# A change to a kernel

A Trainium2 kernel in Tile for eight cores. Each change is traced through the code before it is run; then its result is given, and at the end why.

## The inputs

From the reference program:

~~~python
D_MODEL = 2048
BATCH = 1
SEQ = 512
DEPTH = 1
N_MIXERS = 2
GRID_W = 64
N_HEADS = 16
HEAD_DIM = D_MODEL // N_HEADS
WIN_H_MAX = 8
WIN_W = 16
CONV_WIDTH = 31
D_FF = 4 * D_MODEL
N_CONV_LAYERS = (DEPTH + N_MIXERS - 1) // N_MIXERS
N_NA_LAYERS = DEPTH // N_MIXERS
NORM_EPS = 1e-5
kernel_name = "hybrid_conformer_natten_encoder"
_drawn_inputs = setup_float32
def setup_float32(seed: int = 0) -> dict:
    key = jax.random.key(0)
    ks = jax.random.split(key, 24)
    def nrm(k, shape, scale):
        return jax.random.normal(k, shape, jnp.float32) * scale
    d = D_MODEL
    return {
        "x": nrm(ks[0], (BATCH, SEQ, d), 1.0),
        "norm_mix_g": 1.0 + nrm(ks[1], (DEPTH, d), 0.02),
        "norm_ffn_g": 1.0 + nrm(ks[2], (DEPTH, d), 0.02),
        "final_norm_g": 1.0 + nrm(ks[3], (d,), 0.02),
        "conv_w_pw1": nrm(ks[4], (N_CONV_LAYERS, d, 2 * d), d ** -0.5),
        "conv_b_pw1": nrm(ks[5], (N_CONV_LAYERS, 2 * d), 0.02),
        "conv_w_dw": nrm(ks[6], (N_CONV_LAYERS, CONV_WIDTH, d), CONV_WIDTH ** -0.5),
        "conv_b_dw": nrm(ks[7], (N_CONV_LAYERS, d), 0.02),
        "conv_ln_g": 1.0 + nrm(ks[8], (N_CONV_LAYERS, d), 0.02),
        "conv_ln_b": nrm(ks[9], (N_CONV_LAYERS, d), 0.02),
        "conv_w_pw2": nrm(ks[10], (N_CONV_LAYERS, d, d), d ** -0.5),
        "conv_b_pw2": nrm(ks[11], (N_CONV_LAYERS, d), 0.02),
        "na_w_qkv": nrm(ks[12], (N_NA_LAYERS, d, 3 * d), d ** -0.5),
        "na_b_qkv": nrm(ks[13], (N_NA_LAYERS, 3 * d), 0.02),
        "na_rpb": nrm(ks[14], (N_NA_LAYERS, N_HEADS, 2 * WIN_H_MAX - 1, 2 * WIN_W - 1), 0.1),
        "na_w_o": nrm(ks[15], (N_NA_LAYERS, d, d), d ** -0.5),
        "na_b_o": nrm(ks[16], (N_NA_LAYERS, d), 0.02),
        "ffn_w_up": nrm(ks[17], (DEPTH, d, D_FF), d ** -0.5),
        "ffn_w_down": nrm(ks[18], (DEPTH, D_FF, d), D_FF ** -0.5),
    }
def setup_float32(seed=0):
    import zlib
    import numpy as np
    out = dict(_drawn_inputs(seed))
    spreads = {}
    factors = {'norm_mix_g': 4.394,
     'norm_ffn_g': 3.32,
     'final_norm_g': 8.683,
     'conv_b_pw1': 4.394,
     'conv_ln_g': 4.199,
     'conv_ln_b': 4.88,
     'conv_b_pw2': 3.203,
     'conv_b_dw': 7.13}
    for name, (base, spread) in spreads.items():
        noise = np.random.default_rng([zlib.crc32(name.encode()), seed]).standard_normal(out[name].shape)
        drawn = base * np.exp(spread * noise) if base else spread * noise
        out[name] = __import__('jax').numpy.asarray(drawn.astype(out[name].dtype))
    for name, factor in factors.items():
        out[name] = (out[name] * factor).astype(out[name].dtype)
    return out
def setup_inputs():
    return {k: jnp.asarray(v).astype(jnp.bfloat16) for k, v in setup_float32(0).items()}
~~~

## The kernel

This version passes the check below.

~~~python
from contextlib import ExitStack
import concourse.bass as bass
from concourse import masks, mybir
BF = mybir.dt.bfloat16
F32 = mybir.dt.float32
I32 = mybir.dt.int32
ALU = mybir.AluOpType
ACT = mybir.ActivationFunctionType
ENG = mybir.EngineType
AX = mybir.AxisListType
R8 = ("core_a", "core_b", "hbm")
G8 = [list(range(8))]
T, D, FF = 512, 2048, 8192
EPS = 1e-5
MAGIC = float(0x5F3759DF)
LO, NT = (0, 240), (240, 272)
SBLK = ((0, 112), (0, 128, 144))
def input_shard_spec():
    return {
        "x": (None, None, R8),
        "norm_mix_g": (None, R8),
        "conv_w_dw": (None, None, R8),
        "conv_b_dw": (None, R8),
        "conv_ln_g": (None, R8),
        "conv_ln_b": (None, R8),
        "conv_w_pw2": (None, None, R8),
        "conv_b_pw2": (None, R8),
        "norm_ffn_g": (None, R8),
        "final_norm_g": (R8,),
        "ffn_w_up": (None, None, R8),
        "ffn_w_down": (None, None, R8),
    }
def kernel(tc, ins, outs):
    nc = tc.nc
    V, S, P, TE, SP = nc.vector, nc.scalar, nc.gpsimd, nc.tensor, nc.sync
    out = outs[0][0]
    x = ins["x"][0]
    sync_dep = mybir.DependencyInfo(mybir.DependencyClass.Sync, mybir.DependencyReason.DATA)
    def gate(dma, inst):
        tc.add_manual_dep(dma.ins, inst.ins.name, sync_dep, reason="paces a weights load")
    def rsqrt(pool, v, n, tag, scale=1.0, bias=0.0):
        hx = pool.tile([128, n], F32, name=f"hx_{tag}")
        y = pool.tile([128, n], F32, name=f"y_{tag}")
        t = pool.tile([128, n], F32, name=f"t_{tag}")
        if scale == 1.0 and bias == 0.0:
            z = v
        else:
            zt = pool.tile([128, n], F32, name=f"z_{tag}")
            z = zt[:]
            V.tensor_scalar(out=z, in0=v, scalar1=scale, scalar2=bias, op0=ALU.mult, op1=ALU.add)
        V.tensor_scalar(out=y[:].bitcast(I32), in0=z.bitcast(I32), scalar1=-0.5, scalar2=MAGIC, op0=ALU.mult, op1=ALU.add)
        V.tensor_scalar(out=hx[:], in0=v, scalar1=0.5 * scale, scalar2=0.5 * bias, op0=ALU.mult, op1=ALU.add)
        yb = pool.tile([128, n], BF, name=f"yb_{tag}")
        for o in (y, yb):
            V.tensor_tensor(out=t[:], in0=y[:], in1=y[:], op=ALU.mult)
            V.tensor_tensor(out=t[:], in0=t[:], in1=hx[:], op=ALU.mult)
            V.scalar_tensor_tensor(out=o[:], in0=t[:], scalar=1.5, in1=y[:], op0=ALU.subtract, op1=ALU.mult)
        return yb
    es = ExitStack()
    with es:
        per = es.enter_context(tc.sbuf_pool(name="per", bufs=1))
        wk = es.enter_context(tc.sbuf_pool(name="wk", bufs=2))
        psm = es.enter_context(tc.psum_pool(name="psm", bufs=4))
        pst = es.enter_context(tc.psum_pool(name="pst", bufs=2))
        psc = es.enter_context(tc.psum_pool(name="psc", bufs=2))
        up = [per.tile([128, 16, 256], BF, name=f"up{j}") for j in range(4)]
        dn = [per.tile([128, 8, 2, 256], BF, name=f"dn{j}") for j in range(4)]
        h_all = [[per.tile([128, 8, NT[h]], BF, name=f"ha{h}{c}") for c in range(2)] for h in range(2)]
        ss_all = per.tile([128, 8, 4], F32, name="ssa")
        hnat = per.tile([128, 4, 256], BF, name="hnat")
        r2sq = per.tile([128, 4], F32, name="r2sq")
        gfin = per.tile([128, 256], BF, name="gfin")
        ident = per.tile([128, 128], BF, name="ident")
        s_all = [None, [per.tile([128, 8, NT[1]], BF, name=f"sa1{c}") for c in range(2)]]
        st_all = [per.tile([128, 8, 2, 2 * len(SBLK[h])], F32, name=f"sta{h}") for h in range(2)]
        pw2 = per.tile([128, 16, 256], BF, name="pw2")
        xTr = per.tile([128, 2, 512], BF, name="xTr")
        xTbg = per.tile([128, 2, 512], BF, name="xTbg")
        hb = per.tile([128, 2, 512], BF, name="hb")
        ones1 = per.tile([128, 1], BF, name="ones1")
        prm = per.tile([128, 16], F32, name="prm")
        bg5 = per.tile([128, 2], F32, name="bg5")
        bpg = per.tile([128, 2], F32, name="bpg")
        y = [per.tile([128, 2, NT[h]], BF, name=f"y{h}") for h in range(2)]
        sq = [per.tile([128, 2, NT[h]], BF, name=f"sq{h}") for h in range(2)]
        early = tc.sbuf_pool(name="early", bufs=1)
        ep = early.__enter__()
        s_all[0] = [ep.tile([128, 8, NT[0]], BF, name=f"sa0{c}") for c in range(2)]
        xs = [ep.tile([128, 2, 256], BF, name=f"xs{h}") for h in range(2)]
        xT = [[ep.tile([128, 8, 256], BF, name=f"xT{h}{c}") for c in range(2)] for h in range(2)]
        xg = [[ep.tile([128, 256], BF, name=f"xg{h}{c}") for c in range(2)] for h in range(2)]
        ssx_all = ep.tile([128, 8, 4], F32, name="ssxa")
        rB = ep.tile([128, 512], F32, name="rB")
        w1 = [ep.tile([128, 8, 2, 256], BF, name=f"w1_{c}") for c in range(2)]
        MD = [ep.tile([128, 32, 64], BF, name=f"MD{c}") for c in range(4)]
        U = ep.tile([128, 2, 2, 272], BF, name="U")
        wz = ep.tile([128, 512], BF, name="wz")
        grow = ep.tile([2, 128], BF, name="grow")
        prows = ep.tile([16, 128], BF, name="prows")
        wrow = ep.tile([62, 2, 64], BF, name="wrow")
        gm = ep.tile([128, 2], F32, name="gm")
        man = tc.manual_schedule(engines={ENG.PE, ENG.DVE, ENG.Activation, ENG.SP, ENG.Pool})
        man.__enter__()
        SP.dma_start(out=xs[0][:], in_=x[0:256, :].rearrange("(b p) d -> p b d", p=128))
        pid = SP.partition_id()
        c0 = pid * 256
        S.dma_start(out=grow[:], in_=ins["norm_mix_g"][0].rearrange("(c f) -> c f", f=128))
        S.dma_start(out=xs[1][:], in_=x[256:512, :].rearrange("(b p) d -> p b d", p=128))
        masks.make_identity(nc, ident[:])
        wdv = ins["conv_w_dw"][0].rearrange("t (c j f) -> (t c) j f", c=2, j=2)
        def load_param(e, i):
            nm = ("conv_ln_g", "conv_ln_b", "conv_b_pw2", "norm_ffn_g")[i]
            e.dma_start(out=prows[4 + 2 * i:6 + 2 * i, :], in_=ins[nm][0].rearrange("(c f) -> c f", f=128))
        V.memset(wz[:], 0.0)
        warm = wk.tile([128, 1], F32, name="warm")
        V.memset(warm[:], 0.0)
        S.activation(warm[:], warm[:], ACT.Silu)
        V.memset(U[:], 0.0)
        Tt = ep.tile([128, 2, 2, 32], BF, name="Tt")
        V.memset(Tt[:], 0.0)
        V.memset(ones1[:], 1.0)
        i64 = ep.tile([128, 64], BF, name="i64")
        V.tensor_tensor(out=i64[:], in0=ident[:, 0:64], in1=ident[:, 64:128], op=ALU.add)
        w1v = ins["conv_w_pw1"][0].rearrange("(r c p) (g n) -> p c r g n", c=2, p=128, g=2)
        def load_w1(c, rr, g, after=None):
            d = SP.dma_start(out=w1[c][:, 4 * rr:4 * rr + 4, g, :], in_=w1v[:, c, 4 * rr:4 * rr + 4, g, bass.ds(c0, 256)])
            if after is not None:
                gate(d, after)
        load_w1(0, 0, 1)
        load_w1(0, 0, 0)
        b1 = ins["conv_b_pw1"][0].rearrange("(g n) -> g n", g=2)
        pw2v = ins["conv_w_pw2"][0].rearrange("(k p) n -> p k n", p=128)
        upv = ins["ffn_w_up"][0].rearrange("(k p) n -> p k n", p=128)
        dnv = ins["ffn_w_down"][0].rearrange("(r m p) n -> p r m n", p=128, m=8)
        pieces = []
        for q in range(4):
            ks = slice(4 * q, 4 * q + 4)
            pieces.append((pw2[:, ks, :], pw2v[:, ks, :]))
        for j in range(4):
            for q in range(4):
                ks = slice(4 * q, 4 * q + 4)
                pieces.append((up[j][:, ks, :], upv[:, ks, 256 * j:256 * j + 256]))
        for j in range(4):
            for m in range(2):
                for q in range(2):
                    rs = slice(4 * q, 4 * q + 4)
                    pieces.append((dn[j][:, rs, m, :], dnv[:, rs, 2 * j + m, :]))
        pieces.append((gfin[:], ins["final_norm_g"][:].unsqueeze(0).to_broadcast([128, 256])))
        def feed(after, n=1):
            for _ in range(min(n, len(pieces))):
                o, i = pieces.pop(0)
                gate(SP.dma_start(out=o, in_=i), after)
        pace = {"on": False, "cols": 0}
        def tick(inst, n):
            if pace["on"]:
                pace["cols"] += n
                if pace["cols"] >= 1400:
                    pace["cols"] = 0
                    feed(inst)
        b_a, b_g, ln_g, ln_b, b_p2, g_f = (prm[:, 2 * a:2 * a + 2] for a in range(6))
        b_dw = prm[:, 12:16]
        def warm_pe(n):
            wp = psc.tile([128, 512], F32, name="bc")
            for i in range(n):
                TE.matmul(wp[:], wz[:, 0:128], wz[:], start=(i == 0), stop=(i == n - 1))
        def mix_gain():
            pp = pst.tile([128, 2], BF, name="tr")
            TE.transpose(pp[:], grow[:], ident[0:2, 0:2])
            V.tensor_copy(gm[:], pp[:])
        def params():
            pp = pst.tile([128, 16], BF, name="tr")
            TE.transpose(pp[:], prows[:], ident[0:16, 0:16])
            S.copy(prm[:], pp[:])
            S.activation(bg5[:], pp[:, 2:4], ACT.Copy, scale=0.5)
        def taps():
            pw = psc.tile([64, 2, 62], F32, name="bc")
            for j in range(2):
                TE.matmul(pw[:, j, :], wrow[:, j, :], ident[0:62, 0:62], start=True, stop=True)
            for q in range(2):
                V.tensor_scalar(
                    out=Tt[64 * q:64 * q + 64, :, :, 1 - q:32 - q].rearrange("p c j t -> p j t c"),
                    in0=pw[:].rearrange("p j (t c) -> p j t c", c=2),
                    scalar1=0.5, scalar2=None, op0=ALU.mult)
        def tap_matrix(cj, e, lo=0, hi=32):
            e.tensor_tensor(
                out=MD[cj][:, lo:hi, :], in0=i64[:].unsqueeze(1).to_broadcast([128, hi - lo, 64]),
                in1=Tt[:, cj // 2, cj % 2, lo:hi].unsqueeze(2).to_broadcast([128, hi - lo, 64]), op=ALU.mult)
        def x_half(h, between=None):
            tp = pst.tile([128, 2, 256], BF, name="tr")
            for c in range(2):
                if c == 1 and between is not None:
                    between()
                for b in range(2):
                    TE.transpose(tp[:, c, 128 * b:128 * b + 128], xs[h][:, b, 128 * c:128 * c + 128], ident[:])
            return tp
        def x_half_out(h, tp):
            first = None
            for c in range(2):
                for t in ((0, 128), (128, 256)) if (h, c) == (0, 0) else ((0, 256),):
                    ts = slice(*t)
                    l = V.tensor_scalar(out=xg[h][c][:, ts], in0=tp[:, c, ts], scalar1=gm[:, c:c + 1], scalar2=None, op0=ALU.mult)
                    first = first or l
            S.copy(xTr[:, :, 256 * h:256 * h + 256], tp[:])
            return first
        def send(cc, sem, dst, src):
            inc = cc.remote_dma_broadcast_einops(dst, src, remote_sem=sem, repeat="R p f -> S p R f")
            cc.wait_inc(sem, inc, acquire=[dst])
        def x_stats(h):
            for b in range(2):
                scr = wk.tile([128, 256], BF, name="scr2", bufs=1)
                S.activation(scr[:], xs[h][:, b, :], ACT.Square, accum_out=ssx[:, 2 * h + b:2 * h + b + 1])
        def x_scale():
            v = wk.tile([128, 4], F32, name="xv")
            V.tensor_reduce(out=v[:], in_=ssx_all[:].rearrange("p r s -> p s r"), axis=AX.X, op=ALU.add)
            return rsqrt(wk, v[:], 4, "x", 1.0 / D, EPS)
        def x_scale_rows(r):
            bt = psc.tile([128, 512], F32, name="bc")
            for b in range(4):
                TE.matmul(bt[:, 128 * b:128 * b + 128], r[:, b:b + 1].to_broadcast([128, 128]), ident[:], start=True, stop=True)
            S.copy(rB[:], bt[:])
        def proj_mm(a, h, g, co, c, first, last, rr=None, ts=slice(0, 256)):
            ps = a[2 * co + 1 - g]
            for r in (range(8) if rr is None else range(4 * rr, 4 * rr + 4)):
                l = TE.matmul(ps[:, ts], w1[c][:, r, g, co * 128:co * 128 + 128], xT[h][c][:, r, ts],
                              start=(first and r == 0 and ts.start == 0), stop=(last and r == 7))
                tick(l, 256)
        def glu_gate(a, h, co):
            gp = a[2 * co]
            rb = rB[:, 256 * h:256 * h + 256]
            tg = wk.tile([128, 256], F32, name="tg")
            V.tensor_tensor(out=tg[:], in0=gp[:], in1=rb, op=ALU.mult)
            S.activation(tg[:], tg[:], ACT.Tanh, bias=bg5[:, co:co + 1], scale=0.5)
            return tg
        def glu_a(a, h, co):
            ap = a[2 * co + 1]
            rb = rB[:, 256 * h:256 * h + 256]
            ar = wk.tile([128, 256], F32, name="ar")
            V.tensor_tensor(out=ar[:], in0=ap[:], in1=rb, op=ALU.mult)
            V.tensor_scalar(out=ar[:], in0=ar[:], scalar1=b_a[:, co:co + 1], scalar2=None, op0=ALU.add)
            return ar
        def glu_u(ar, h, co, th, js=(0, 1)):
            i0 = 8 + h * 128
            for j in js:
                for q in range(2):
                    V.scalar_tensor_tensor(
                        out=U[64 * q:64 * q + 64, co, j, i0:i0 + 128], in0=th[64 * j:64 * j + 64, q:256:2], scalar=1.0,
                        in1=ar[64 * j:64 * j + 64, q:256:2], op0=ALU.add, op1=ALU.mult)
        def glu_out(a, h, co, th):
            glu_u(glu_a(a, h, co), h, co, th)
        def conv_mm(h, c):
            n = NT[h] // 2 + 1
            cv = [psm.tile([128, n], F32, name="mm"), psc.tile([128, n], F32, name="bc")]
            for j in range(2):
                cj = 2 * c + j
                for d in range(16):
                    o = LO[h] // 2 + d
                    last = TE.matmul(cv[j][:], MD[cj][:, 2 * d:2 * d + 2, :], U[:, c, j, o:o + n], start=(d == 0), stop=(d == 15))
                    tick(last, n)
            return cv
        def conv_out(h, c, cv):
            n = NT[h] // 2
            for j in range(2):
                js = slice(64 * j, 64 * j + 64)
                for p in range(2):
                    ps = slice(64 * p, 64 * p + 64)
                    o = y[h][js, c, p * n:p * n + n]
                    i = cv[j][ps, p:p + n]
                    b = b_dw[ps, 2 * c + j:2 * c + j + 1]
                    if j == 0:
                        V.tensor_scalar(out=o, in0=i, scalar1=b, scalar2=None, op0=ALU.add)
                    else:
                        S.activation(o, i, ACT.Identity, bias=b)
                V.tensor_tensor(out=sq[h][js, c, :], in0=y[h][js, c, :], in1=y[h][js, c, :], op=ALU.mult)
        def stats(h, cc, sem):
            nb = len(SBLK[h])
            sp_ = pst.tile([128, 2, 2 * nb], F32, name="tr")
            for c in range(2):
                for i, src in enumerate((y[h], sq[h])):
                    for b, t0 in enumerate(SBLK[h]):
                        l = TE.matmul(sp_[:, c, nb * i + b:nb * i + b + 1], src[:, c, t0:t0 + 128], ones1[:], start=True, stop=True)
            ss = wk.tile([128, 2, 2 * nb], F32, name=f"stl{h}")
            V.tensor_scalar(out=ss[:], in0=sp_[:], scalar1=1.0 / D, scalar2=None, op0=ALU.mult)
            inc = cc.remote_dma_broadcast_einops(st_all[h][:], ss[:], remote_sem=sem, repeat="R p c f -> S p R c f")
            cc.wait_inc(sem, inc, acquire=[st_all[h][:]])
            return l
        def ln_stats(h):
            nb = len(SBLK[h])
            e = wk.tile([128, 2 * nb], F32, name=f"lnE{h}")
            first = V.tensor_reduce(out=e[:], in_=st_all[h][:].rearrange("p r c s -> p s (r c)"), axis=AX.X, op=ALU.add)
            v = wk.tile([128, nb], F32, name=f"lnV{h}")
            V.tensor_tensor(out=v[:], in0=e[:, 0:nb], in1=e[:, 0:nb], op=ALU.mult)
            V.tensor_tensor(out=v[:], in0=e[:, nb:2 * nb], in1=v[:], op=ALU.subtract)
            V.tensor_scalar(out=v[:], in0=v[:], scalar1=0.0, scalar2=EPS, op0=ALU.max, op1=ALU.add)
            r = rsqrt(wk, v[:], nb, f"ln{h}")
            mr = wk.tile([128, nb], BF, name=f"lnM{h}")
            V.tensor_tensor(out=mr[:], in0=e[:, 0:nb], in1=r[:], op=ALU.mult)
            return r, mr
        def ln_apply(h, r, mr, cc, sems, between=None):
            bc = []
            for src in (r, mr):
                bt = psc.tile([128, 272], F32, name="bc")
                for b, t0 in enumerate(SBLK[h]):
                    k = max(0, 128 * b - t0)
                    TE.matmul(bt[:, t0 + k:t0 + 128], src[:, b:b + 1].to_broadcast([128, 128]), ident[:, k:128],
                              start=True, stop=True)
                bc.append(bt)
            for c in range(2):
                t1 = wk.tile([128, NT[h]], F32, name="t1")
                V.tensor_tensor(out=t1[:], in0=y[h][:, c, :], in1=bc[0][:, 0:NT[h]], op=ALU.mult)
                V.tensor_tensor(out=t1[:], in0=t1[:], in1=bc[1][:, 0:NT[h]], op=ALU.subtract)
                sl = wk.tile([128, NT[h]], BF, name="sl")
                S.activation(sl[:], t1[:], ACT.Silu, bias=ln_b[:, c:c + 1], scale=ln_g[:, c:c + 1])
                send(cc, sems[c], s_all[h][c][:], sl[:])
                if between is not None:
                    between(c)
        def pw2_mm(h):
            ps = [psm.tile([128, NT[h]], F32, name="mm") for _ in range(2)]
            for c in range(2):
                for m in range(2):
                    for r in range(8):
                        l = TE.matmul(ps[m][:], pw2[:, 2 * r + c, 128 * m:128 * m + 128], s_all[h][c][:, r, :],
                                      start=(c == 0 and r == 0), stop=(c == 1 and r == 7))
                        tick(l, NT[h])
                if c == 0:
                    pace["on"] = False
            return ps
        def pw2_out(h, ps, cc, sems):
            lo, hi = LO[h], LO[h] + NT[h]
            for m in range(2):
                hg = wk.tile([128, NT[h]], BF, name="hg")
                V.scalar_tensor_tensor(out=hg[:].rearrange("d (n p) -> d n p", p=2), in0=ps[m][:].rearrange("d (p n) -> d n p", p=2), scalar=g_f[:, m:m + 1], in1=xTbg[:, m, lo:hi].rearrange("d (n p) -> d n p", p=2),
                                       op0=ALU.mult, op1=ALU.add)
                send(cc, sems[m], h_all[h][m][:], hg[:])
            for m in range(2):
                V.scalar_tensor_tensor(out=hb[:, m, lo:hi].rearrange("d (n p) -> d n p", p=2), in0=ps[m][:].rearrange("d (p n) -> d n p", p=2), scalar=b_p2[:, m:m + 1], in1=xTr[:, m, lo:hi].rearrange("d (n p) -> d n p", p=2),
                                       op0=ALU.add, op1=ALU.add)
        def h_natural(b, ssl):
            tp = pst.tile([128, 256], BF, name="tr")
            for m in range(2):
                TE.transpose(tp[:, 128 * m:128 * m + 128], hb[:, m, 128 * b:128 * b + 128], ident[:])
            V.tensor_copy(hnat[:, b, :], tp[:])
            scr = wk.tile([128, 256], BF, name="scr2", bufs=1)
            S.activation(scr[:], tp[:], ACT.Square, accum_out=ssl[:, b:b + 1])
        def x_residual():
            V.tensor_tensor(out=bpg[:], in0=b_p2, in1=g_f, op=ALU.mult)
            for m in range(2):
                S.activation(xTbg[:, m, :], xTr[:, m, :], ACT.Identity, bias=bpg[:, m:m + 1], scale=g_f[:, m:m + 1])
        def up_mm(h, m, c, ps):
            for r in range(8):
                l = TE.matmul(ps[:], up[m // 2][:, 2 * r + c, 128 * (m % 2):128 * (m % 2) + 128], h_all[h][c][:, r, :],
                              start=(c == 0 and r == 0), stop=(c == 1 and r == 7))
            return l
        def up_out(h, ps):
            rl = wk.tile([128, NT[h]], BF, name="rl")
            S.activation(rl[:], ps[:], ACT.Relu)
            fs = wk.tile([128, NT[h]], BF, name="fs", bufs=4)
            V.tensor_tensor(out=fs[:], in0=rl[:], in1=rl[:], op=ALU.mult)
            return fs
        def up_tile(h):
            return psm.tile([128, NT[h]], F32, name="mm")
        ssx = wk.tile([128, 4], F32, name="ssx")
        with tc.collective(replica_groups=G8, sems=12, stream="a",
                           shared_outs=[t[:] for hh in xT for t in hh] + [t[:] for t in s_all[0] + h_all[0]]
                           + [t[:] for t in st_all] + [ssx_all[:]]) as cc:
            sm = cc.sems
            P.dma_start(out=wrow[:], in_=wdv)
            for i in range(2):
                load_param(P, i)
            warm_pe(4)
            tp0 = x_half(0, mix_gain)
            x_stats(0)
            load_param(S, 3)
            load_param(S, 2)
            S.dma_start(out=prows[12:16, :].rearrange("a (q f) -> a q f", q=2),
                        in_=ins["conv_b_dw"].rearrange("o (c f) -> (o c) f", f=64).unsqueeze(1).to_broadcast([4, 2, 64]))
            l = x_half_out(0, tp0)
            for rr, g in ((1, 1), (1, 0)):
                load_w1(0, rr, g, l)
            for g in range(2):
                SP.dma_start(out=prows[2 * g:2 * g + 2, :], in_=b1[g, bass.ds(c0, 256)].rearrange("(c f) -> c f", f=128))
            for rr in range(2):
                for g in (1, 0):
                    load_w1(1, rr, g)
            send(cc, sm[0], xT[0][0][:, :, 0:128], xg[0][0][:, 0:128])
            send(cc, sm[11], xT[0][0][:, :, 128:256], xg[0][0][:, 128:256])
            x_stats(1)
            send(cc, sm[2], ssx_all[:], ssx[:])
            send(cc, sm[1], xT[0][1][:], xg[0][1][:])
            tp1 = x_half(1)
            warm_pe(7)
            a = [psm.tile([128, 256], F32, name="mm") for _ in range(4)]
            c0_blocks = [(rr, blk) for rr in range(2) for blk in range(2)]
            def c0_block(rr, blk):
                for g in (1, 0):
                    for co in range(2):
                        proj_mm(a, 0, g, co, 0, True, False, rr, slice(128 * blk, 128 * blk + 128))
            c0_block(*c0_blocks[0])
            taps()
            tap_matrix(1, P)
            r = x_scale()
            x_half_out(1, tp1)
            tap_matrix(0, V)
            send(cc, sm[3], xT[1][0][:], xg[1][0][:])
            send(cc, sm[4], xT[1][1][:], xg[1][1][:])
            tap_matrix(2, P)
            tap_matrix(3, V, 0, 16)
            tap_matrix(3, P, 16, 32)
            for rr, blk in c0_blocks[1:]:
                c0_block(rr, blk)
            x_scale_rows(r)
            params()
            for co, rr, g in ((0, 0, 1), (1, 0, 1), (0, 0, 0), (0, 1, 1), (1, 0, 0), (0, 1, 0), (1, 1, 1), (1, 1, 0)):
                proj_mm(a, 0, g, co, 1, False, True, rr)
                pace["on"] = pace["on"] or (co, rr, g) == (0, 1, 0)
            g10 = pst.tile([128, 256], F32, name="tr")
            glu_out(a, 0, 0, glu_gate(a, 0, 0))
            a1 = [g10, None, None, None]
            pace["on"] = True
            proj_mm(a1, 1, 1, 0, 0, True, False)
            cv0 = conv_mm(0, 0)
            pace["on"] = False
            glu_out(a, 0, 1, glu_gate(a, 0, 1))
            conv_out(0, 0, cv0)
            cv1 = conv_mm(0, 1)
            conv_out(0, 1, cv1)
            a = [g10] + [psm.tile([128, 256], F32, name="mm") for _ in range(3)]
            proj_mm(a, 1, 1, 0, 1, False, True)
            stats(0, cc, sm[5])
            pace["on"], pace["cols"] = True, 1400
            x_residual()
            th = glu_gate(a, 1, 0)
            for c in range(2):
                proj_mm(a, 1, 0, 0, c, c == 0, c == 1)
            r, mr = ln_stats(0)
            proj_mm(a, 1, 1, 1, 0, True, False)
            proj_mm(a, 1, 1, 1, 1, False, True, 0)
            ar = glu_a(a, 1, 0)
            ln_apply(0, r, mr, cc, sm[6:8], lambda c: glu_u(ar, 1, 0, th, (c,)))
            proj_mm(a, 1, 1, 1, 1, False, True, 1)
            th = glu_gate(a, 1, 1)
            pace["on"] = False
            for c in range(2):
                proj_mm(a, 1, 0, 1, c, c == 0, c == 1)
            glu_out(a, 1, 1, th)
            cv0 = conv_mm(1, 0)
            conv_out(1, 0, cv0)
            pace["on"], pace["cols"] = True, 1400
            ps = pw2_mm(0)
            pw2_out(0, ps, cc, sm[8:10])
            pace["on"] = True
            cv1 = conv_mm(1, 1)
            conv_out(1, 1, cv1)
            pace["on"] = False
            ups = [up_tile(0), up_tile(0)]
            up_mm(0, 0, 0, ups[0])
            up_mm(0, 1, 0, ups[1])
            feed(stats(1, cc, sm[10]))
        early.__exit__(None, None, None)
        fpool = es.enter_context(tc.sbuf_pool(name="fpool", bufs=1))
        f = [fpool.tile([128, 8, 512], BF, name=f"f{m}") for m in range(8)]
        fin = [up[b][:].rearrange("p k n -> p (k n)")[:, 0:2064].bitcast(F32).rearrange("p (r f) -> p r f", r=8) for b in range(4)]
        with tc.collective(replica_groups=G8, sems=9, stream="b",
                           shared_outs=[t[:] for t in f] + [ss_all[:]]
                           + [t[:] for t in s_all[1] + h_all[1]]) as cc:
            sm = cc.sems
            fwait = [[] for _ in range(4)]
            def send_f(h, m, fs):
                dst = f[m][:, :, LO[h]:LO[h] + NT[h]]
                k = 0 if h == 0 else max(1, m - 4)
                fwait[k].append((cc.remote_dma_broadcast_einops(dst, fs[:], remote_sem=sm[k], repeat="R p f -> S p R f"), dst))
                if m in ((7,) if h == 0 else (5, 6, 7)):
                    cc.wait_inc(sm[k], sum(i for i, _ in fwait[k]), acquire=[d for _, d in fwait[k]])
            for m in range(8):
                if m < 2:
                    u = ups[m]
                else:
                    u = up_tile(0)
                    up_mm(0, m, 0, u)
                if m == 3:
                    ln_apply(1, r, mr, cc, sm[5:7])
                l = up_mm(0, m, 1, u)
                send_f(0, m, up_out(0, u))
                if m not in (0, 2, 3, 5):
                    feed(l, 1 + (m == 7))
                if m == 0:
                    r, mr = ln_stats(1)
                if m == 5:
                    ps = pw2_mm(1)
                    pw2_out(1, ps, cc, sm[7:9])
            ssl = wk.tile([128, 4], F32, name="ssl")
            ups = [up_tile(1), up_tile(1)]
            for m in range(2):
                up_mm(1, m, 0, ups[m])
            for m in range(8):
                if m < 2:
                    u = ups[m]
                else:
                    u = up_tile(1)
                    up_mm(1, m, 0, u)
                l = up_mm(1, m, 1, u)
                send_f(1, m, up_out(1, u))
                feed(l, 1 if m < 6 else len(pieces))
                if m < 4:
                    h_natural(m, ssl)
                if m == 3:
                    send(cc, sm[4], ss_all[:], ssl[:])
            V.tensor_reduce(out=r2sq[:], in_=ss_all[:].rearrange("p r s -> p s r"), axis=AX.X, op=ALU.add)
            V.tensor_scalar(out=r2sq[:], in0=r2sq[:], scalar1=1.0 / D, scalar2=EPS, op0=ALU.mult, op1=ALU.add)
            V.reciprocal(r2sq[:], r2sq[:])
        epst = wk.tile([128, 1], F32, name="epst")
        V.memset(epst[:], EPS)
        root = wk.tile([128, 1], F32, name="root")
        S.activation(root[:], epst[:], ACT.Sqrt)
        fin3 = up[3][:].rearrange("p k n -> p (k n)")[:, 0:2048].bitcast(F32).rearrange("p (r f) -> p r f", r=8)
        sf3 = per.tile([128, 8, 2], F32, name="sf3")
        with tc.collective(replica_groups=G8, sems=6, stream="a", shared_outs=fin[0:3] + [fin3, sf3[:]]) as cc:
            sm = cc.sems
            def inv_rms(ss):
                sf = wk.tile([128, 1], F32, name="sf")
                V.tensor_reduce(out=sf[:], in_=ss, axis=AX.X, op=ALU.add)
                rt = wk.tile([128, 1], F32, name="rt")
                S.activation(rt[:], sf[:], ACT.Sqrt, bias=epst[:, 0:1], scale=1.0 / D)
                rf = wk.tile([128, 1], F32, name="rf")
                V.reciprocal(rf[:], rt[:])
                return rf
            def down(ps, b, lo, hi, ms=range(8)):
                for m in ms:
                    for r in range(8):
                        TE.matmul(ps[:], f[m][:, r, 128 * b:128 * b + 128], dn[m // 2][:, r, m % 2, lo:hi],
                                  start=(m == 0 and r == 0), stop=(m == 7 and r == 7))
            d01 = [psm.tile([128, 256], F32, name="mm") for _ in range(2)]
            down(d01[0], 0, 0, 256, range(6))
            down(d01[1], 1, 0, 256, range(2))
            for b in range(3):
                if b < 2:
                    ps = d01[b]
                    down(ps, b, 0, 256, range(2 if b else 6, 8))
                else:
                    ps = psm.tile([128, 256], F32, name="mm")
                    down(ps, b, 0, 256)
                h2 = wk.tile([128, 256], F32, name="h2")
                V.scalar_tensor_tensor(out=h2[:], in0=ps[:], scalar=r2sq[:, b:b + 1], in1=hnat[:, b, :],
                                       op0=ALU.mult, op1=ALU.add)
                msg = wk.tile([128, 129], F32, name="msg")
                scr = wk.tile([128, 256], BF, name="scr2", bufs=1)
                S.activation(scr[:], h2[:], ACT.Square, accum_out=msg[:, 128:129])
                V.tensor_tensor(out=msg[:, 0:128].bitcast(BF), in0=h2[:], in1=gfin[:], op=ALU.mult)
                send(cc, sm[b], fin[b], msg[:])
                rf = inv_rms(fin[b][:, :, 128:129].rearrange("p r s -> p s r"))
                ot = wk.tile([128, 8, 256], BF, name="scr")
                ov = out[128 * b:128 * b + 128, :].rearrange("p (r f) -> p r f", r=8)
                for i in range(2):
                    rs = slice(4 * i, 4 * i + 4)
                    V.tensor_scalar(out=ot[:, rs], in0=fin[b][:, rs, 0:128].bitcast(BF), scalar1=rf[:, 0:1], scalar2=None, op0=ALU.mult)
                    SP.dma_start(out=ov[:, rs], in_=ot[:, rs])
            b = 3
            sq3 = wk.tile([128, 2], F32, name="sq3")
            for hf, (lo, hi) in enumerate(((0, 192), (192, 256))):
                n = hi - lo
                ps = psm.tile([128, n], F32, name="mm")
                down(ps, b, lo, hi)
                h2 = wk.tile([128, n], F32, name="h2")
                V.scalar_tensor_tensor(out=h2[:], in0=ps[:], scalar=r2sq[:, b:b + 1], in1=hnat[:, b, lo:hi],
                                       op0=ALU.mult, op1=ALU.add)
                scr = wk.tile([128, 256], BF, name="scr2", bufs=1)
                S.activation(scr[:, 0:n], h2[:], ACT.Square, accum_out=sq3[:, hf:hf + 1])
                msg = wk.tile([128, n // 2], F32, name="msg3")
                V.tensor_tensor(out=msg[:].bitcast(BF), in0=h2[:], in1=gfin[:, lo:hi], op=ALU.mult)
                if hf == 1:
                    send(cc, sm[5], sf3[:], sq3[:])
                send(cc, sm[3 + hf], fin3[:, :, lo // 2:hi // 2], msg[:])
            rf = inv_rms(sf3[:].rearrange("p r s -> p (r s)"))
            ot = wk.tile([128, 8, 256], BF, name="scr")
            ov = out[128 * b:128 * b + 128, :].rearrange("p (r f) -> p r f", r=8)
            for i in range(4):
                rs = slice(2 * i, 2 * i + 2)
                if i < 3:
                    V.tensor_scalar(out=ot[:, rs], in0=fin3[:, rs].bitcast(BF), scalar1=rf[:, 0:1], scalar2=None, op0=ALU.mult)
                    SP.dma_start(out=ov[:, rs], in_=ot[:, rs])
                else:
                    S.activation(ot[:, rs], fin3[:, rs].bitcast(BF), ACT.Copy, scale=rf[:, 0:1])
                    S.dma_start(out=ov[:, rs], in_=ot[:, rs])
        man.__exit__(None, None, None)
~~~

## The check

Each version is built for the chip and then run in the instruction-level simulator with its race detector on. The run must end, and the outputs must be finite and agree with the reference within bounds. A version can fail by a data race, a semaphore race, a deadlock, NaN or inf, wrong values, a read of memory that it has not written, or a refusal by the build. The simulator fills memory that was never written with NaN and refuses most reads of bytes that still belong to an earlier tile. Tile gives a tile its slot at its first write; tiles of one tag take their slots in the order in which the code first writes them, while other ready work may be reordered; a deadlock over slots is found when the kernel is built.

## Change 1, to the kernel above

~~~diff
--- before.py
+++ after.py
@@ -78,7 +78,7 @@
         xTbg = per.tile([128, 2, 512], BF, name="xTbg")
         hb = per.tile([128, 2, 512], BF, name="hb")
         ones1 = per.tile([128, 1], BF, name="ones1")
-        prm = per.tile([128, 16], F32, name="prm")
+        prm = per.tile([128, 24], F32, name="prm")
         bg5 = per.tile([128, 2], F32, name="bg5")
         bpg = per.tile([128, 2], F32, name="bpg")
         y = [per.tile([128, 2, NT[h]], BF, name=f"y{h}") for h in range(2)]
@@ -93,10 +93,17 @@
         rB = ep.tile([128, 512], F32, name="rB")
         w1 = [ep.tile([128, 8, 2, 256], BF, name=f"w1_{c}") for c in range(2)]
         MD = [ep.tile([128, 32, 64], BF, name=f"MD{c}") for c in range(4)]
-        U = ep.tile([128, 2, 2, 272], BF, name="U")
+        U = ep.tile([128, 2, 2, 136], BF, name="U")
+        Un = [ep.tile([128, 4, 72], BF, name=f"Un{c}") for c in range(2)]
+        U4 = [ep.tile([128, 4, 76], BF, name=f"U4{c}") for c in range(2)]
+        T4 = ep.tile([128, 2, 4, 36], BF, name="T4")
+        M4 = []
+        for i in range(8):
+            v = dn[1 + i // 3][:].rearrange("p r m n -> p (r m n)")
+            M4.append(v[:, 1152 * (i % 3):1152 * (i % 3) + 1152].rearrange("p (s f) -> p s f", f=32))
         wz = ep.tile([128, 512], BF, name="wz")
         grow = ep.tile([2, 128], BF, name="grow")
-        prows = ep.tile([16, 128], BF, name="prows")
+        prows = ep.tile([24, 128], BF, name="prows")
         wrow = ep.tile([62, 2, 64], BF, name="wrow")
         gm = ep.tile([128, 2], F32, name="gm")
         man = tc.manual_schedule(engines={ENG.PE, ENG.DVE, ENG.Activation, ENG.SP, ENG.Pool})
@@ -118,9 +125,14 @@
         V.memset(U[:], 0.0)
         Tt = ep.tile([128, 2, 2, 32], BF, name="Tt")
         V.memset(Tt[:], 0.0)
+        P.memset(T4[:], 0.0)
+        for c in range(2):
+            P.memset(U4[c][:], 0.0)
         V.memset(ones1[:], 1.0)
         i64 = ep.tile([128, 64], BF, name="i64")
         V.tensor_tensor(out=i64[:], in0=ident[:, 0:64], in1=ident[:, 64:128], op=ALU.add)
+        i32 = ep.tile([128, 32], BF, name="i32")
+        V.tensor_tensor(out=i32[:], in0=i64[:, 0:32], in1=i64[:, 32:64], op=ALU.add)
         w1v = ins["conv_w_pw1"][0].rearrange("(r c p) (g n) -> p c r g n", c=2, p=128, g=2)
         def load_w1(c, rr, g, after=None):
             d = SP.dma_start(out=w1[c][:, 4 * rr:4 * rr + 4, g, :], in_=w1v[:, c, 4 * rr:4 * rr + 4, g, bass.ds(c0, 256)])
@@ -154,11 +166,11 @@
         def tick(inst, n):
             if pace["on"]:
                 pace["cols"] += n
-                if pace["cols"] >= 1400:
+                if pace["cols"] >= 1200:
                     pace["cols"] = 0
                     feed(inst)
         b_a, b_g, ln_g, ln_b, b_p2, g_f = (prm[:, 2 * a:2 * a + 2] for a in range(6))
-        b_dw = prm[:, 12:16]
+        b_dw, b_dw4 = prm[:, 12:16], prm[:, 16:24]
         def warm_pe(n):
             wp = psc.tile([128, 512], F32, name="bc")
             for i in range(n):
@@ -168,8 +180,8 @@
             TE.transpose(pp[:], grow[:], ident[0:2, 0:2])
             V.tensor_copy(gm[:], pp[:])
         def params():
-            pp = pst.tile([128, 16], BF, name="tr")
-            TE.transpose(pp[:], prows[:], ident[0:16, 0:16])
+            pp = pst.tile([128, 24], BF, name="tr")
+            TE.transpose(pp[:], prows[:], ident[0:24, 0:24])
             S.copy(prm[:], pp[:])
             S.activation(bg5[:], pp[:, 2:4], ACT.Copy, scale=0.5)
         def taps():
@@ -181,6 +193,16 @@
                     out=Tt[64 * q:64 * q + 64, :, :, 1 - q:32 - q].rearrange("p c j t -> p j t c"),
                     in0=pw[:].rearrange("p j (t c) -> p j t c", c=2),
                     scalar1=0.5, scalar2=None, op0=ALU.mult)
+            pw = psc.tile([32, 4, 62], F32, name="bc")
+            for g in range(4):
+                TE.matmul(pw[:, g, :], wrow[:, g // 2, 32 * (g % 2):32 * (g % 2) + 32], ident[0:62, 0:62], start=True, stop=True)
+            for q in range(4):
+                S.activation(T4[32 * q:32 * q + 32, :, :, 4 - q:35 - q].rearrange("p c g t -> p g t c"),
+                             pw[:].rearrange("p g (t c) -> p g t c", c=2), ACT.Copy, scale=0.5)
+        def tap_matrix4(i, e):
+            e.tensor_tensor(
+                out=M4[i], in0=i32[:].unsqueeze(1).to_broadcast([128, 36, 32]),
+                in1=T4[:, i // 4, i % 4, :].unsqueeze(2).to_broadcast([128, 36, 32]), op=ALU.mult)
         def tap_matrix(cj, e, lo=0, hi=32):
             e.tensor_tensor(
                 out=MD[cj][:, lo:hi, :], in0=i64[:].unsqueeze(1).to_broadcast([128, hi - lo, 64]),
@@ -238,15 +260,49 @@
             V.tensor_tensor(out=ar[:], in0=ap[:], in1=rb, op=ALU.mult)
             V.tensor_scalar(out=ar[:], in0=ar[:], scalar1=b_a[:, co:co + 1], scalar2=None, op0=ALU.add)
             return ar
-        def glu_u(ar, h, co, th, js=(0, 1)):
-            i0 = 8 + h * 128
-            for j in js:
+        def glu_n(ar, co, th, lo, hi, k):
+            o = Un[co][:, :, k:k + (hi - lo) // 4].rearrange("p q i -> p i q")
+            V.scalar_tensor_tensor(out=o, in0=th[:, lo:hi].rearrange("p (i q) -> p i q", q=4), scalar=1.0,
+                                   in1=ar[:, lo:hi].rearrange("p (i q) -> p i q", q=4), op0=ALU.add, op1=ALU.mult)
+        def spread4(co, g):
+            for q in range(4):
+                V.tensor_copy(U4[co][32 * q:32 * q + 32, g, 0:72], Un[co][32 * g:32 * g + 32, q, :])
+        def glu_u(ar, co, th):
+            i0 = 8
+            for j in range(2):
                 for q in range(2):
                     V.scalar_tensor_tensor(
                         out=U[64 * q:64 * q + 64, co, j, i0:i0 + 128], in0=th[64 * j:64 * j + 64, q:256:2], scalar=1.0,
                         in1=ar[64 * j:64 * j + 64, q:256:2], op0=ALU.add, op1=ALU.mult)
-        def glu_out(a, h, co, th):
-            glu_u(glu_a(a, h, co), h, co, th)
+        def glu_out(a, co, th):
+            ar = glu_a(a, 0, co)
+            glu_u(ar, co, th)
+            glu_n(ar, co, th, 224, 256, 0)
+        def conv4_mm(c):
+            n = NT[1] // 4
+            cv = [psm.tile([128, 2, n], F32, name="mm"), psc.tile([128, 2, n], F32, name="bc")]
+            for g in range(4):
+                for d in range(9):
+                    l = TE.matmul(cv[g % 2][:, g // 2, :], M4[4 * c + g][:, 4 * d:4 * d + 4, :], U4[c][:, g, d:d + n],
+                                  start=(d == 0), stop=(d == 8))
+                    tick(l, n)
+            return cv
+        def conv4_out(c, cv):
+            n = NT[1] // 4
+            for g in range(4):
+                gs = slice(32 * g, 32 * g + 32)
+                for p in range(4):
+                    ps = slice(96 - 32 * p, 128 - 32 * p)
+                    o = y[1][gs, c, p * n:p * n + n]
+                    i = cv[g % 2][ps, g // 2, :]
+                    b = b_dw4[ps, 4 * c + g:4 * c + g + 1]
+                    if g % 2 == 0:
+                        V.tensor_scalar(out=o, in0=i, scalar1=b, scalar2=None, op0=ALU.add)
+                    else:
+                        S.activation(o, i, ACT.Identity, bias=b)
+                if g % 2:
+                    gs = slice(32 * g - 32, 32 * g + 32)
+                    V.tensor_tensor(out=sq[1][gs, c, :], in0=y[1][gs, c, :], in1=y[1][gs, c, :], op=ALU.mult)
         def conv_mm(h, c):
             n = NT[h] // 2 + 1
             cv = [psm.tile([128, n], F32, name="mm"), psc.tile([128, n], F32, name="bc")]
@@ -328,11 +384,11 @@
             lo, hi = LO[h], LO[h] + NT[h]
             for m in range(2):
                 hg = wk.tile([128, NT[h]], BF, name="hg")
-                V.scalar_tensor_tensor(out=hg[:].rearrange("d (n p) -> d n p", p=2), in0=ps[m][:].rearrange("d (p n) -> d n p", p=2), scalar=g_f[:, m:m + 1], in1=xTbg[:, m, lo:hi].rearrange("d (n p) -> d n p", p=2),
+                V.scalar_tensor_tensor(out=hg[:].rearrange("d (n p) -> d n p", p=2 + 2 * h), in0=ps[m][:].rearrange("d (p n) -> d n p", p=2 + 2 * h), scalar=g_f[:, m:m + 1], in1=xTbg[:, m, lo:hi].rearrange("d (n p) -> d n p", p=2 + 2 * h),
                                        op0=ALU.mult, op1=ALU.add)
                 send(cc, sems[m], h_all[h][m][:], hg[:])
             for m in range(2):
-                V.scalar_tensor_tensor(out=hb[:, m, lo:hi].rearrange("d (n p) -> d n p", p=2), in0=ps[m][:].rearrange("d (p n) -> d n p", p=2), scalar=b_p2[:, m:m + 1], in1=xTr[:, m, lo:hi].rearrange("d (n p) -> d n p", p=2),
+                V.scalar_tensor_tensor(out=hb[:, m, lo:hi].rearrange("d (n p) -> d n p", p=2 + 2 * h), in0=ps[m][:].rearrange("d (p n) -> d n p", p=2 + 2 * h), scalar=b_p2[:, m:m + 1], in1=xTr[:, m, lo:hi].rearrange("d (n p) -> d n p", p=2 + 2 * h),
                                        op0=ALU.add, op1=ALU.add)
         def h_natural(b, ssl):
             tp = pst.tile([128, 256], BF, name="tr")
@@ -373,6 +429,8 @@
             load_param(S, 2)
             S.dma_start(out=prows[12:16, :].rearrange("a (q f) -> a q f", q=2),
                         in_=ins["conv_b_dw"].rearrange("o (c f) -> (o c) f", f=64).unsqueeze(1).to_broadcast([4, 2, 64]))
+            S.dma_start(out=prows[16:24, :].rearrange("a (q f) -> a q f", q=4),
+                        in_=ins["conv_b_dw"].rearrange("o (c f) -> (o c) f", f=32).unsqueeze(1).to_broadcast([8, 4, 32]))
             l = x_half_out(0, tp0)
             for rr, g in ((1, 1), (1, 0)):
                 load_w1(0, rr, g, l)
@@ -405,6 +463,8 @@
             tap_matrix(2, P)
             tap_matrix(3, V, 0, 16)
             tap_matrix(3, P, 16, 32)
+            tap_matrix4(0, P)
+            tap_matrix4(1, P)
             for rr, blk in c0_blocks[1:]:
                 c0_block(rr, blk)
             x_scale_rows(r)
@@ -413,20 +473,23 @@
                 proj_mm(a, 0, g, co, 1, False, True, rr)
                 pace["on"] = pace["on"] or (co, rr, g) == (0, 1, 0)
             g10 = pst.tile([128, 256], F32, name="tr")
-            glu_out(a, 0, 0, glu_gate(a, 0, 0))
+            glu_out(a, 0, glu_gate(a, 0, 0))
             a1 = [g10, None, None, None]
             pace["on"] = True
             proj_mm(a1, 1, 1, 0, 0, True, False)
             cv0 = conv_mm(0, 0)
             pace["on"] = False
-            glu_out(a, 0, 1, glu_gate(a, 0, 1))
+            glu_out(a, 1, glu_gate(a, 0, 1))
             conv_out(0, 0, cv0)
             cv1 = conv_mm(0, 1)
             conv_out(0, 1, cv1)
             a = [g10] + [psm.tile([128, 256], F32, name="mm") for _ in range(3)]
             proj_mm(a, 1, 1, 0, 1, False, True)
             stats(0, cc, sm[5])
-            pace["on"], pace["cols"] = True, 1400
+            tap_matrix4(2, P)
+            tap_matrix4(4, P)
+            tap_matrix4(3, V)
+            pace["on"], pace["cols"] = True, 1200
             x_residual()
             th = glu_gate(a, 1, 0)
             for c in range(2):
@@ -435,22 +498,34 @@
             proj_mm(a, 1, 1, 1, 0, True, False)
             proj_mm(a, 1, 1, 1, 1, False, True, 0)
             ar = glu_a(a, 1, 0)
-            ln_apply(0, r, mr, cc, sm[6:8], lambda c: glu_u(ar, 1, 0, th, (c,)))
+            def spread(c):
+                if c == 0:
+                    glu_n(ar, 0, th, 0, 256, 8)
+                for g in ((0,), (1, 2, 3))[c]:
+                    spread4(0, g)
+            ln_apply(0, r, mr, cc, sm[6:8], spread)
+            tap_matrix4(5, P)
+            tap_matrix4(6, P)
             proj_mm(a, 1, 1, 1, 1, False, True, 1)
             th = glu_gate(a, 1, 1)
             pace["on"] = False
             for c in range(2):
                 proj_mm(a, 1, 0, 1, c, c == 0, c == 1)
-            glu_out(a, 1, 1, th)
-            cv0 = conv_mm(1, 0)
-            conv_out(1, 0, cv0)
-            pace["on"], pace["cols"] = True, 1400
+            ar = glu_a(a, 1, 1)
+            glu_n(ar, 1, th, 0, 256, 8)
+            cv0 = conv4_mm(0)
+            conv4_out(0, cv0)
+            for g in range(4):
+                spread4(1, g)
+            tap_matrix4(7, V)
+            pace["on"], pace["cols"] = True, 1200
             ps = pw2_mm(0)
             pw2_out(0, ps, cc, sm[8:10])
             pace["on"] = True
-            cv1 = conv_mm(1, 1)
-            conv_out(1, 1, cv1)
+            cv1 = conv4_mm(1)
+            conv4_out(1, cv1)
             pace["on"] = False
+            print("LEFT", len(pieces))
             ups = [up_tile(0), up_tile(0)]
             up_mm(0, 0, 0, ups[0])
             up_mm(0, 1, 0, ups[1])
~~~

### Trace

1. The diff, hunk by hunk.
 - `prm` grows to 24 columns.
 - `U` shrinks to 136 positions. `Un`, `U4`, `T4` are new. `M4` is eight views inside `dn[1..3]`. `prows` grows to 24 rows.
 - GpSimd memsets `T4` and `U4`; VectorE builds `i32`.
 - The pace threshold moves from 1400 to 1200, and `b_dw4` is cut from `prm`.
 - `params` transposes 24 rows. `taps` takes a second `bc` tile and fills `T4`. `tap_matrix4` fills `M4`.
 - `glu_n`, `spread4`, `conv4_mm` and `conv4_out` replace the h=1 convolution.
 - `pw2_out` un-permutes with factor `2 + 2 * h`.
 - One more bias DMA is added, the call sites are edited, and a build-time `print` appears.

2. `M4` lives in memory that weight loads will overwrite. Each `dn[j]` holds 8*2*256 = 4096 elements per partition; `1152 * (i % 3)` ends at 3456, so three views fit. Indices 0-2 go to `dn[1]`, 3-5 to `dn[2]`, 6-7 to `dn[3]`. Does any `feed` write `dn[1]` before the convolution reads it? `pieces` has pw2 at 0-3, up at 4-19, dn[0] at 20-23, dn[1] at 24-27, dn[2] at 28-31, dn[3] at 32-35 and gfin at 36. Feeds must be counted.

3. Count with threshold 1200.
 - Pace turns on after the sixth c=1 projection; 8 matmuls of 256 remain: feed 1 at the fifth, cols 768.
 - `proj_mm(a1, 1, 1, 0, 0, ...)`: feeds 2 and 3, cols 256.
 - `conv_mm(0, 0)`, n=121, 32 matmuls: feeds at the 8th, 18th and 28th, so 6. Pace then turns off.
 - Restarted at 1200, 16 matmuls: the first feeds, then every fifth: 10, cols 0.
 - The next 8: 11, cols 768. Four: 12, cols 512. Four: 13. Pace off.
 - `conv4_mm(0)` runs with pace off. `pw2_mm(0)` from 1200: the first of 16 feeds, then every fifth (5*240 = 1200): 17, cols 0.
 - `conv4_mm(1)`: 36 matmuls of 68; 18*68 = 1224, so feeds at the 18th and 36th: 19.
 Thus 18 pieces are left and piece 24 is untouched while `M4` is in use. `feed(stats(1, ...))` is the 20th; the up loop adds m=1, 4, 6, and two at m=7 reach piece 24. The load of `dn[1]` therefore follows all `M4` reads in program order, and Tile's write-after-read tracking on the `dn` tile holds it back.

4. Are the weights still there on time? pw2 (0-3) is fed by count 4, before `pw2_mm(0)`. up[3] (16-19) is complete at count 20, before m=6. The final `len(pieces)` at m=6 drains everything, dn included, before `down`. Every element of `dn` is overwritten by its pieces, so no tap survives.

5. Tap algebra. `i64` is 1 where p%64==f; adding its two halves gives `i32`, 1 where p%32==f. The second `taps` matmul uses `wrow[:, g // 2, 32 * (g % 2)...]`, channels c*128+32g+f, giving [32, 62] per g. `T4[32q.., 4 - q:35 - q]` is 31 wide, matching `(t c)` with t=31. Tap t sits at s = t+4-q, so s runs 1..34 inside 36, and the GpSimd memset covers the rest.

6. Does output time land right? In `conv4_mm`, row 32σ+f sums T4 at s=4d+σ, so t=4d+σ-4+q, against `U4` position d+i, time base+4(d+i)+q. With the 15-tap padding implied by the old code, output time is base+4i+19-σ. `ps = slice(96 - 32 * p, ...)` gives σ=3-p, time base+16+4i+p. `glu_n(ar, co, th, 224, 256, 0)` makes position 0 time 224, so the output is 240+4i+p, which is LO[1] with n=68. First output: 240-15=225, held. Last: 511+15=526; position 8+67=75 is within 76, and positions 72-75 stay zero from the memset.

7. Who writes `Un`? `glu_out` writes 0-7 for each co from half 0; the later `glu_n(..., 0, 256, 8)` writes 8-71. `spread4(0, ·)` comes in `spread`, after its `glu_n` at c==0; g=0 then, g=1,2,3 at c==1: all four. `spread4(1, ·)` precedes `conv4_mm(1)`. Both `Un` writers and the spreading copies are on VectorE, ordered under Tile's dependencies. `th` and `ar` are the (1,0) tiles when the closure runs, before being rebound.

8. Old half 0 with the short `U`: `i0 = 8`, 128 positions, end 136. `conv_mm(0, ·)` reads at most 15+121 = 136. It is exactly in bounds.

9. All eight `M4`: 0, 1, 2, 4, 5, 6 on GpSimd, 3 and 7 on VectorE. 0-3 are issued before `conv4_mm(0)` and 7 before `conv4_mm(1)`. Operands are SBUF, legal for GpSimd, which cannot touch PSUM per the Trainium skill's PSUM page. `T4` is copied out of PSUM by ScalarE, so that holds.

10. PSUM banks. `conv4_mm` puts g=0,2 in one `mm` tile and g=1,3 in one `bc` tile. Does start=True for g=2 wipe g=0? The same PSUM page says it clears bits, not data, and g=0 has finished its nine matmuls; its data remains. In `conv4_out`, VectorE reads even g from one bank and ScalarE odd g from the other, so no bank collision between them. Outputs go to SBUF. Tile sizes are 544 bytes; `pw` is 4*62*4 = 992 bytes, below 2 KiB.

11. Slots: `mm` has four; three of `a` plus cv0, then the pw2 tiles reuse `a` slots freed by `glu_gate`/`glu_a`. The requests match the former order. The extra `bc` in `taps` follows `warm_pe` and the first `pw`, whose reads need only VectorE; its own reads need only ScalarE after the early memset. No cycle appears.

12. Bias: `prows[16:24]` gets row a=4c+g with 32 channels repeated four times; transposed, partition 32σ+f of column 16+a holds channel 32a+f. `b_dw4[ps, 4 * c + g...]` matches the input's partitions. All 24 rows are written before `params`. Starts are multiples of 32, and 32-partition spans fit.

13. Order of y[1]: phase-major p*68+i. `stats` and `ln_apply` use the same columns by position, so a permutation is harmless; s_all[1] and pw2 keep it. `pw2_out` reads `(p n)` with p=4 for h=1 and 2 for h=0, writing natural order for both `hg` and `hb`. 4*68=272 matches.

14. Space, padded to 32 bytes: `per` 112928, `early` 69408 (above `fpool`'s 65536), `wk` 26368. Total 208704 against about 212,800; it fits by about 4 KiB.

15. Weighing: the riskiest access is the `M4` views in `dn[1..3]`; `pieces.append((dn[j][:, rs, m, :], ...))`, placed after pw2, up and dn[0], keeps loads of dn[1] until the 25th feed, while 19 are issued by the end of `conv4_mm(1)`. Nothing else found stays open; the forecast is a pass.

Verdict before the run: it passes the check (chance of passing: 88 in 100).

### Result

The version passed the check.

## Why change 1 passed

A near version read memory that it had not written, or went out of bounds:

~~~text
concourse.bass_interp.WorkerFailure: Worker process crashed during simulation: 1 (exit code 1), 2 (exit code 1), 6 (exit code 1), 8 (exit code 1)
Worker 1 raised RuntimeError: Attempt to read data for sbuf tensor up3_112 (id: 9) accessed memory that's uninitialized
(The other workers' errors are in this exception's `raised`, and on stderr.)
~~~

From that version to this one:

~~~diff
--- before.py
+++ after.py
@@ -167,5 +167,5 @@
             if pace["on"]:
                 pace["cols"] += n
-                if pace["cols"] >= 1400:
+                if pace["cols"] >= 1200:
                     pace["cols"] = 0
                     feed(inst)
@@ -490,5 +490,5 @@
             tap_matrix4(4, P)
             tap_matrix4(3, V)
-            pace["on"], pace["cols"] = True, 1400
+            pace["on"], pace["cols"] = True, 1200
             x_residual()
             th = glu_gate(a, 1, 0)
@@ -519,5 +519,5 @@
                 spread4(1, g)
             tap_matrix4(7, V)
-            pace["on"], pace["cols"] = True, 1400
+            pace["on"], pace["cols"] = True, 1200
             ps = pw2_mm(0)
             pw2_out(0, ps, cc, sm[8:10])
@@ -526,4 +526,5 @@
             conv4_out(1, cv1)
             pace["on"] = False
+            print("LEFT", len(pieces))
             ups = [up_tile(0), up_tile(0)]
             up_mm(0, 0, 0, ups[0])
~~~

The weak place is the feed schedule. `feed` issues `pieces` in order; the last piece of `up[3]` is the 20th, and `up_mm(0, 6, ...)` is the first to read `up[3]`. The 20th feed must stand before it in the code.

The new convolution ticks less: `conv4_mm(1)` gives 36 matmuls of 68 columns (2448), where `conv_mm(1, 1)` gave 32 of 137 (4384). With 1400, counted by hand, the near version has 14 feeds after `pw2_mm(0)`, 16 after `conv4_mm(1)`, 17 after `feed(stats(1, cc, sm[10]))`, and m=1 and m=4 make 19. The loop's next feed follows the m=6 matmuls. They read a quarter of `up[3]` that no earlier line has written, which fits the message's `up3_112 ... uninitialized`; the message names no instruction, but every later matmul on `up[3]` stands after the 20th feed, so only those of m=6 fit.

The kernel before the change also used 1400, and its wider `conv_mm(1, 1)` gave one feed more: exactly 20. `if pace["cols"] >= 1200:` with the two restarts at 1200 gives 19 after `conv4_mm(1)`, 20 after `stats`, 22 before m=6. The rule comes from the code and the message: no write earlier in the program means nothing to wait for. The pass settles nothing about the chip.

The trace in hindsight. The forecast was right. Steps 3 and 4 decided it: 19 feeds after `conv4_mm(1)`, the 20th at `stats`, and "up[3] (16-19) is complete at count 20, before m=6". Recounted, these agree; the space total 208704 also agrees. Step 2 put its question only as loads arriving too early over `M4`; step 4 covered the late side of `up[3]` in one sentence, and the closing step named the early side as the riskiest. The margin of two feeds, and its loss with 1400, went unstated. The pass settles, for the simulator, the `M4` aliasing, the four-phase time order and the space. No step rested on left-out lines.

To carry over. When a change shrinks matmuls whose column counts pace the issue of weight loads, recount the loads up to the first reader of each weight tile, checking for loads that come too late as well as too early.
